# A change to a kernel

A Trainium2 kernel in raw Bass. Each change is traced through the code before it is run; then its result is given, and at the end why.

## The inputs

From the reference program:

~~~python
D_MODEL = 1024
BATCH = 1
SEQ = 256
DEPTH = 2
DEC_BATCH = 1
DEC_SEQ = 512
PAST_LEN = 128
GRID_W = 64
N_MIXERS = 2
N_RET_LAYERS = (DEPTH + 1) // 2
N_NA_LAYERS = DEPTH // 2
RET_HEADS = 4
RET_QK_DIM = D_MODEL // RET_HEADS
RET_V_DIM = 2 * D_MODEL // RET_HEADS
RET_CHUNK = 128
ROPE_THETA = 10000.0
NA_HEADS = 16
NA_HEAD_DIM = D_MODEL // NA_HEADS
NA_MAX_ROWS = 8
NA_WIN_COLS = 16
NA_Q_COLS = 16
NA_BAND_COLS = 32
N_EXPERTS = 16
EC_CAPACITY = 2
D_FF_EXPERT = D_MODEL
PLE_DIM = 256
NORM_EPS = 1e-6
kernel_name = "hybrid_retention_natten_ec_encoder"
F32 = jnp.float32
_drawn_inputs = setup_inputs
def setup_inputs(seed: int = 0) -> dict:
    key = jax.random.key(seed)
    ks = jax.random.split(key, 24)
    def nrm(k, shape, scale):
        return jax.random.normal(k, shape, F32) * scale
    def gain(k, shape):
        return 1.0 + 0.05 * jax.random.normal(k, shape, F32)
    D = D_MODEL
    base_logit = jnp.asarray(np.log(2.0 ** (5 + np.arange(RET_HEADS)) - 1.0), F32)
    return {
        "x_prompt": nrm(ks[0], (BATCH, SEQ, D), 1.0),
        "x_sample": nrm(ks[1], (DEC_BATCH, DEC_SEQ, D), 1.0),
        "p_prompt": nrm(ks[2], (DEPTH, BATCH, SEQ, PLE_DIM), 1.0),
        "p_sample": nrm(ks[3], (DEPTH, DEC_BATCH, DEC_SEQ, PLE_DIM), 1.0),
        "ret_w_in": nrm(ks[4], (N_RET_LAYERS, D, 6 * D), D ** -0.5),
        "ret_decay_logit": base_logit[None, None, :] + nrm(ks[5], (N_RET_LAYERS, 2, RET_HEADS), 0.1),
        "ret_gn_w": gain(ks[6], (N_RET_LAYERS, 2 * D)),
        "ret_w_out": nrm(ks[7], (N_RET_LAYERS, 2 * D, D), (2 * D) ** -0.5),
        "na_w_in": nrm(ks[8], (N_NA_LAYERS, D, 3 * D), D ** -0.5),
        "na_rpb": nrm(ks[9], (N_NA_LAYERS, NA_HEADS, 2 * NA_MAX_ROWS - 1, 2 * NA_WIN_COLS - 1), 0.1),
        "na_w_out": nrm(ks[10], (N_NA_LAYERS, D, D), D ** -0.5),
        "mix_norm": gain(ks[11], (DEPTH, D)),
        "ffn_norm": gain(ks[12], (DEPTH, D)),
        "ple_norm": gain(ks[13], (DEPTH, D)),
        "router_w": nrm(ks[14], (DEPTH, D, N_EXPERTS), D ** -0.5),
        "exp_w_gate": nrm(ks[15], (DEPTH, N_EXPERTS, D, D_FF_EXPERT), D ** -0.5),
        "exp_w_up": nrm(ks[16], (DEPTH, N_EXPERTS, D, D_FF_EXPERT), D ** -0.5),
        "exp_w_down": nrm(ks[17], (DEPTH, N_EXPERTS, D_FF_EXPERT, D), D_FF_EXPERT ** -0.5),
        "ple_w_up": nrm(ks[18], (DEPTH, PLE_DIM, D), PLE_DIM ** -0.5),
        "ple_w_gate": nrm(ks[19], (DEPTH, D, D), D ** -0.5),
        "final_norm": gain(ks[20], (D,)),
    }
def setup_inputs(seed=0):
    import zlib
    import numpy as np
    out = dict(_drawn_inputs(seed))
    spreads = {}
    factors = {'na_rpb': 3.38, 'ple_norm': 3.877}
    for name, (base, spread) in spreads.items():
        noise = np.random.default_rng([zlib.crc32(name.encode()), seed]).standard_normal(out[name].shape)
        drawn = base * np.exp(spread * noise) if base else spread * noise
        out[name] = __import__('jax').numpy.asarray(drawn.astype(out[name].dtype))
    for name, factor in factors.items():
        out[name] = (out[name] * factor).astype(out[name].dtype)
    return out
~~~

## The kernel

This version passes the check below. Parts that the changes do not touch are left out, as marked.

~~~python
from contextlib import ExitStack
import numpy as np
import concourse.bass as bass
from concourse import mybir
ALU = mybir.AluOpType
ACT = mybir.ActivationFunctionType
AX_X = mybir.AxisListType.X
F32 = mybir.dt.float32
F32R = mybir.dt.float32r
BF16 = mybir.dt.bfloat16
U32 = mybir.dt.uint32
P = 128
D = 1024
DT = D // P
SEQ_P, SEQ_S = 256, 512
TOK = SEQ_P + SEQ_S
TT = TOK // P
GROUPS = [(0, SEQ_P), (SEQ_P, SEQ_S)]
HALF = 512
# ... lines 20 to 23 left out
GRID_W = 64
NA_HEADS, NA_DH = 16, 64
QUAD = 4
QUADS = NA_HEADS // QUAD
ROWS_P, ROWS_S = SEQ_P // GRID_W, SEQ_S // GRID_W
COLS_P, COLS_S = P // ROWS_P, P // ROWS_S
# ... lines 30 to 32 left out
WIDE_S, WIDE_P = 3 * COLS_S, 3 * COLS_P
# ... lines 34 to 41 left out
MASKED = -1e30
MOE_USES = ["g0", "u0", "g1", "u1", "y0", "y1"]
RING = 4
NA_KEYS = [(0, 2, 0), (0, 2, 256), (2, 2, 512), (2, 3, 768), (3, 3, 768), (4, 2, 1152)]
MASK_W = 1408
def at(base, per, i):
    return base + i * per if per else base
class Plan:
# ... lines 50 to 52 left out
    def add(self, phase, keys, passes=1):
        places = [place for _, place in keys]
        local = {}
        for key, place in keys:
            local[place] = local.get(place, 0) + 1
            per = places.count(place) if passes > 1 else 0
            self.where[phase, key] = (place, self.count[place] + local[place], per)
        for place, n in local.items():
            self.count[place] += n * passes
    def get(self, phase, key, i):
        place, first, per = self.where[phase, key]
        return place, first, per, at(first, per, i)
class Chain:
    def __init__(self, eng, sem):
        self.eng, self.sem, self.base, self.local, self.i, self.per = eng, sem, 0, 0, 0, 0
    def link(self, ins):
        ins.then_inc(self.sem, 1)
        self.local += 1
        self.eng.wait_ge(self.sem, at(self.base + self.local, self.per, self.i))
    def enter(self, i, per):
        self.base += self.local
        self.local, self.i, self.per = 0, i, per
# ... lines 75 to 78 left out
def chunk_count(phase, c, i=0):
    return {"first": c + 1, "moe": at(c + 9, 12, i), "last": 12 * (EXPERTS - 1) + c - 3,
            "down": 12 * EXPERTS + c - 11}[phase]
def half_count(phase, c, i=0):
# ... lines 83 to 88 left out
    for g, (_, n) in enumerate(GROUPS):
# ... lines 90 to 100 left out
NA_DENSE = {2 * f + half: (("qk", f), (half,)) for f in range(4) for half in range(2)}
NA_DENSE.update({8: (("v", 2), (0, 1)), 9: (("v", 3), (0, 1)), 10: (("v", 4), (0,)), 11: (("v", 4), (1,)),
                 12: (("v", 5), (0,)), 13: (("v", 5), (1,))})
NA_NEXT = [("nqk", f) for f in range(4)] + [("nv", t) for t in range(2)]
# ... lines 105 to 109 left out
    for c, (steps, before) in enumerate(NA_SPLITS):
# ... lines 111 to 115 left out
def na_step(u, more):
    units = na_units()
    n = len(units)
    part = lambda k: units[k] if 0 <= k < n else None
    dense = NA_DENSE.get(u)
    if dense and not more and dense[0][0][0] == "n":
        dense = None
    before = NA_DENSE.get(u - 1)
    ready = before[0] if before and before[1][-1] == 1 and (more or before[0][0][0] != "n") else None
    return part(u), part(u - 2), part(u - 3), part(u - 4), dense, ready
def na_keys(more):
    keys = []
    for u in range(NA_STEPS):
        score, trans, out, close, dense, _ = na_step(u, more)
        if score:
            keys.append(("s", u))
        if trans:
            keys.append(("pt", u - 2))
        if out and out[1] == 0:
            keys.append(("o", out[0]))
        if close and close[1] == QUAD - 1:
# ... lines 137 to 149 stand in the diff
          na_w_in, na_rpb_padded, na_w_out, mix_norm, ffn_norm, ple_norm, router_w, exp_w_gate, exp_w_up,
          exp_w_down, ple_w_up, ple_w_gate, final_norm, rope_cos, rope_sin, row_minus_col, col_mask,
          y_prompt, y_sample):
    ctx = ExitStack()
    with ctx:
        def sb(name, shape, dt=F32):
            return ctx.enter_context(nc.sbuf_tensor(name, shape, dt))
        def sem(name):
            return ctx.enter_context(nc.semaphore(name))
        rows_normed = [nc.dram_tensor(f"rows_normed{l}", [TOK, D], F32, kind="Internal").ap() for l in range(2)]
        rows_summed = [nc.dram_tensor(f"rows_summed{l}", [TOK, D], F32, kind="Internal").ap() for l in range(2)]
        bias_s = nc.dram_tensor("bias_s", [COLS_S, NA_HEADS, RPB_A, WIDE_S], F32, kind="Internal").ap()
        bias_p = nc.dram_tensor("bias_p", [COLS_P, NA_HEADS, A_P, WIDE_P], F32, kind="Internal").ap()
# ... lines 163 to 165 left out
        def put(name, shape, at_kb, dt=F32):
            return nc.alloc_sbuf_tensor_at(name, shape, dt, offset=arena + int(at_kb * KB))
# ... lines 168 to 175 left out
        bias = put("bias", [P, QUAD, 8 * WIDE_S + 4 * WIDE_P], 176)
# ... lines 177 to 197 left out
        m_lt = [put(f"m_lt{l}", [EXPERTS, TOK], 192 + 4 * l) for l in range(2)]
        m_lg = [put(f"m_lg{l}", [P, TT, EXPERTS], 195 + 4 * l) for l in range(2)]
        m_at = [put(f"m_at{l}", [SPREAD, SEQ_S], 192 + 4 * l) for l in range(2)]
        m_af = [put(f"m_af{l}", [P, SEQ_S // P, SPREAD], 194 + 4 * l) for l in range(2)]
        e_w = [put(f"e_w{c}", [P, 2, 2048], kb, F32R) for c, kb in enumerate((16, 74, 176, 16, 32))]
        e_pt = [put(f"e_pt{k}", [P, 2, TOK], 32 + 6 * k, F32R) for k in range(2)]
# ... lines 204 to 213 stand in the diff
        ident = sb("ident", [P, P])
        ident16 = sb("ident16", [P, P], BF16)
        mask = sb("mask", [P, MASK_W], BF16)
        rw_parts = [sb(f"rw_parts{k}", [P, 2, DT, EXPERTS], F32R) for k in range(2)]
        sumsq = sb("sumsq", [P, 8])
# ... lines 219 to 233 left out
        mx = sb("mx", [P, 2])
        nmx = sb("nmx", [P, 2])
        den = sb("den", [P, 2, QUAD])
        rden = sb("rden", [P, QUAD])
        bank = [ctx.enter_context(nc.psum_tensor(f"bank{b}", [P, HALF], F32)) for b in range(8)]
        psum, slot = Plan(8), Plan(12)
# ... lines 240 to 249 left out
        def plan_ple(l):
# ... lines 251 to 258 left out
            psum.add(f"ple{l}", keys)
        def plan_inputs(l):
            psum.add(f"inputs{l}", [(("pt", j), j) for j in range(TT // 2)])
        def halves(t):
            return (0, 1) if t < TT - 1 else (1, 0)
        psum.add("norm0", norm_uses)
        psum.add("ret", psum_keys(ret_keys()), RET_HEADS)
        psum.add("norm1", norm_uses)
# ... lines 267 to 273 stand in the diff
        psum.add("naout", psum_keys([("out", t, f) for f in range(2) for t in range(TT)]))
        psum.add("norm4", norm_uses)
        plan_moe(1)
        plan_inputs(1)
        plan_ple(1)
        for l in range(2):
            slot.add(f"moe{l}", [(c, c) for c in range(12)], EXPERTS)
        chunks = {"ret": [], "ple": [], "na": [], "naout": []}
        for g, (_, n) in enumerate(GROUPS):
            nt = n // P
            chunks["ret"] += [(2, None), (2, ("qk", g, 3)), (1, None), (1, ("v", g, nt - 1)),
# ... lines 285 to 295 left out
        def plan_chunks(phase, kind, passes=1):
# ... lines 297 to 341 left out
        moe_pad = [sem(f"moe_pad{l}") for l in range(2)]
        moe_added = [sem(f"moe_added{l}") for l in range(2)]
        moe_y_free = [sem(f"moe_y_free{l}") for l in range(2)]
        resid_saved = [sem(f"resid_saved{l}") for l in range(2)]
        resid_in = [sem(f"resid_in{t}") for t in range(TT)]
# ... lines 347 to 352 stand in the diff
            if first > 1 or per:
                pe.wait_ge(bank_free[b], at(first - 1, per, i))
            return bank[b], bank_full[b]
        def filled(eng, phase, key, i=0):
            b, _, _, n = psum.get(phase, key, i)
            eng.wait_ge(bank_full[b], n)
            return bank[b], bank_free[b]
        def matmuls_done(eng, phase, key, i=0):
            b, _, _, n = psum.get(phase, key, i)
            eng.wait_ge(bank_full[b], n)
        def drained(eng, phase, key, i=0):
            b, _, _, n = psum.get(phase, key, i)
            eng.wait_ge(bank_free[b], n)
        def split_done(eng, l, phase, c, i=0):
            eng.wait_ge(moe_wl[l], chunk_count(phase, c, i))
        def parts_used(eng, l, phase, c, i=0):
            if c % 2 == 0:
                eng.wait_ge(moe_wused[l], half_count(phase, c, i))
            else:
                matmuls_done(eng, f"{phase}{l}", MOE_USES[c // 2], i)
        def hold(eng):
            eng.sem_inc(held, 1)
        def prompt_ready(eng, key, q):
# ... lines 376 to 381 stand in the diff
        def part_free(eng, phase, end_phase, c, i=0, kind=None, before=0):
            end = chunks[kind or phase][c][1]
            if end is None:
                _, first, per, _ = goes_on.get(phase, c, 0)
                eng.wait_ge(part_used, at(first - before * per, per, i))
            else:
                b, first, per, _ = psum.get(end_phase, end, 0)
                eng.wait_ge(bank_full[b], at(first - before * per, per, i))
        def piece(phase, k, n=2048):
            w = n // pieces_of(phase)
            return slice(k * w, (k + 1) * w)
        def high_of_chunk(act, phase, c, i=0, dst=None, pieces=None):
            n_dmas = chunks[phase.rstrip("01") if phase[0] in "pr" else phase][c][0]
            b, first, per, _ = raw_loads.get(phase, (c, n_dmas - 1), 0)
            for k in pieces or range(pieces_of(phase)):
                if k == 0:
                    act.wait_ge(raw_full[b], at(16 * first, 16 * per, i))
                cols = piece(phase, k)
                nc.scalar.copy((d_parts[:, b, 0, :] if dst is None else dst)[:, cols], raw[:, b, cols]).then_inc(part_h, 1)
        def low_of_chunk(dve, phase, c, i=0, dst=None, pieces=None):
            b = buffer_of(phase, c)
            high, low = (d_parts[:, b, 0, :], d_parts[:, b, 1, :]) if dst is None else dst
            for k in pieces or range(pieces_of(phase)):
                cols = piece(phase, k)
                dve.wait_ge(part_h, splits_n.get(phase, (c, k), i)[3])
# ... lines 407 to 427 left out
        def tile_rows(src, t, order):
            if not order:
                return [(src[t * P:(t + 1) * P, :], resid[:, t, :])]
            rows, cols, first, k = (ROWS_P, COLS_P, 0, t) if t < 2 else (ROWS_S, COLS_S, SEQ_P, t - 2)
# ... lines 432 to 439 left out
        def _(sp):
# ... lines 441 to 461 left out
            for c in range(len(chunks["ret"])):
                if c == 2:
# ... lines 464 to 466 left out
                    sp.dma_start(mask[:], col_mask.bitcast(BF16)).then_inc(const_in, 16)
# ... lines 468 to 488 left out
            def moe_loads(l, *before):
# ... lines 490 to 511 left out
                rows = natural_rows if l else column_rows
# ... lines 513 to 571 left out
        def _(pool):
            chain = Chain(pool, pool_step)
            gains = [mix_norm[0], ffn_norm[0], ple_norm[0], mix_norm[1], ffn_norm[1], ple_norm[1], final_norm]
            def load_gain(n):
                pool.dma_start(gain[:, n % 2, :], gains[n].rearrange("(a d) -> a d", a=1).broadcast_to([P, D]))\
                    .then_inc(gain_in[n % 2], 16)
# ... lines 578 to 596 left out
            def norm(n, l=None, order=0):
                for t in range(TT):
                    root(n, t)
                if l is not None:
                    rows = grid_rows if order else natural_rows
# ... lines 602 to 606 left out
            def mixture(l, order):
                pool.wait_ge(resid_saved[l], 16 * row_dmas(order))
                pool.wait_ge(rows_out[l], 16 * row_dmas(order))
                drained(pool, f"route{l}", "idx")
# ... lines 611 to 616 left out
                def scatter(phase, i, n, rows=m_y):
                    if phase != "down":
                        drained(pool, f"{phase}{l}", "y1", i)
                    chain.link(nc.gpsimd.tensor_copy(idx_out[:], idx_t[:, bass.ds(n, 1)]))
                    if phase == "down":
                        drained(pool, f"{phase}{l}", "y1", i)
                    hold(pool)
                    nc.gpsimd.indirect_dma_start(
                        out=rows_summed[l], out_offset=bass.IndirectOffsetOnAxis(ap=idx_out[:, :], axis=0),
                        in_=rows[:, :], in_offset=None, compute_op=ALU.add).then_inc(moe_added[l], 16)
                    pool.wait_ge(moe_added[l], at(16, 16, n))
# ... lines 628 to 647 left out
            def load_bias(q, g):
                rows, cols, table, w, lo = ((ROWS_P, COLS_P, bias_p, WIDE_P, 8 * WIDE_S),
                                            (ROWS_S, COLS_S, bias_s, WIDE_S, 0))[g]
                for r in range(rows):
                    a = rows - 1 - r
                    src = table[:, bass.ds(q * QUAD, QUAD), a:a + rows, :].rearrange("c h a w -> c h (a w)")
                    pool.dma_start(bias[r * cols:(r + 1) * cols, :, lo:lo + rows * w], src).then_inc(na_bias[g], 16)
            norm(0)
            load_gain(1)
            matmuls_done(pool, "norm0", ("t", TT - 1, 1))
            pool.dma_start(r_gn[:, :], ret_gn_w.broadcast_to([P, 2 * D])).then_inc(gn_in, 16)
            with pool.Fori(0, RET_HEADS) as h:
                chain.enter(h, TT)
                for t in range(TT):
                    pool.wait_ge(ret_var, at(t + 1, TT, h))
                    hold(pool)
                    rsqrt(mv[:, t, 1:2], 1.0, mvr[:, t:t + 1], t).then_inc(ret_rstd, 1)
                chain.leave(RET_HEADS)
# ... lines 666 to 672 stand in the diff
                load_bias(0, g)
            with pool.Fori(0, QUADS - 1) as q:
# ... lines 675 to 680 stand in the diff
        @block.scalar
        def _(act):
            def resid_wait(n, t):
                if n == 0:
                    act.wait_ge(x_in[0 if t < 2 else 1], 16)
                elif n == 1:
                    drained(act, "ret", ("out", 1, 3, 1), RET_HEADS - 1)
                elif n in (2, 5):
                    first = ROWS_P if t < 2 else ROWS_S
# ... lines 690 to 692 left out
                else:
                    drained(act, "naout", ("out", t, 1))
            def squares(n, t):
# ... lines 696 to 700 left out
                nc.scalar.activation(normed(n, t), resid[:, t, :], ACT.Square,
                                     accum_out=sumsq[:, t:t + 1]).then_inc(norm_sq[n], 1)
            def high_columns(n, t, phase, kind):
                for c in range(2):
                    b, _ = filled(act, phase, (kind, t, c))
# ... lines 706 to 714 left out
            nc.scalar.activation(lgt[:, 2, :], lgt[:, 1, :], ACT.Exp, scale=-1.0).then_inc(decay_exp, 1)
            norm(0)
            with act.Fori(0, RET_HEADS) as h:
                for g, (_, n) in enumerate(GROUPS):
# ... lines 719 to 731 left out
                    for t in range(nt):
                        b, done = filled(act, "ret", ("v", g, t), h)
                        nc.scalar.copy(r_v[:, t, :], b[:, :]).then_inc(done, 1)
                    split(5)
                    split(6)
                    def transposed(t):
                        b, _ = filled(act, "ret", ("tr", g, t), h)
# ... lines 739 to 748 left out
            nc.scalar.copy(rw_parts[0][:], rw[:]).then_inc(rw_h, 1)
            def mixture(l, order):
                for k, (a, w) in enumerate(((0, 512), (512, 256))):
                    b, done = filled(act, f"route{l}", f"lt{k}")
                    nc.scalar.copy(m_lt[l][:, a:a + w], b[0:EXPERTS, 0:w]).then_inc(done, 1)
                drained(act, f"route{l}", "logit")
                nc.scalar.activation(m_lg[l][:], m_lg[l][:], ACT.Exp).then_inc(moe_exp[l], 1)
                def high(phase, key, i, dst, c):
                    b, _ = filled(act, phase, key, i)
# ... lines 758 to 809 left out
                def output(phase, f, i, n):
                    b, done = filled(act, f"{phase}{l}", f"y{f}", i)
                    if f == 0 and phase == "down":
                        drained(act, f"last{l}", "u1")
                    elif f == 0:
                        act.wait_ge(moe_y_free[l], at(1, 1, n))
# ... lines 816 to 843 left out
                for j in range(TT // 2):
                    b, _ = filled(act, f"inputs{l}", ("pt", j))
# ... lines 846 to 848 left out
            def embedding(l):
                n, phase = 3 * l + 2, f"ple{l}"
                def up(a, z):
                    for k in range(a, z):
                        t, f = k // 2, k % 2
                        b, done = filled(act, phase, ("u", t, f))
                        nc.scalar.copy(e_us[:, t, f * HALF:(f + 1) * HALF], b[:, :]).then_inc(done, 1)
# ... lines 856 to 874 left out
                for t in range(TT):
# ... lines 876 to 878 left out
                    if l == 0 and t == TT - 1:
                        matmuls_done(act, phase, ("g", t, 1))
                        high_of_chunk(act, "na0", 0)
                    gate(t, 1)
                    if l == 0 and t == TT - 1:
                        high_of_chunk(act, "na0", 1)
# ... lines 885 to 887 left out
                        high_columns(n + 1, t - 1, phase, "T3")
                    squares(n + 1, t)
            norm(1)
            mixture(0, 0)
            embedding(0)
# ... lines 893 to 908 stand in the diff
            def attention(phase, q, i):
                n = len(na_units())
                for u in range(NA_STEPS):
                    score, trans, _, close, _, ready = na_step(u, phase == "na")
                    if ready:
                        product_out(phase, ready, q, i)
                    if trans and u % 2 == 0:
                        w = NA_KEYS[trans[0]][1] * P
                        b, done = filled(act, phase, ("pt", u - 2), i)
                        nc.scalar.copy(n_pt[:, 0, 0:w], b[:, 0:w]).then_inc(done, 1)
                    if score:
                        t, h = score
                        w = NA_KEYS[t][1] * P
                        act.wait_ge(na_max, at(u + 1, n, q))
# ... lines 923 to 928 stand in the diff
                            matmuls_done(act, phase, before, i)
                        high_of_chunk(act, ph, c, i, pieces=[k])
                    if close and close[1] == QUAD - 1:
                        t = close[0]
                        b, done = filled(act, phase, ("tr", t), i)
                        nc.scalar.copy(n_ot[:, bass.ds(q * 2, 2), t * P:(t + 1) * P],
                                       b[:, 0:2 * P].rearrange("p (f n) -> p f n", f=2)).then_inc(done, 1)
            with act.Fori(0, QUADS - 1) as q:
                attention("na", q, q)
            attention("nal", QUADS - 1, 0)
            for t in range(TT):
                drained(act, "nal", ("tr", t))
                nc.scalar.copy(xt[0][:, :, t * P:(t + 1) * P], n_ot[:, :, t * P:(t + 1) * P]).then_inc(na_th, 1)
# ... lines 942 to 948 left out
        def _(pe):
            def transposes(phase, key, srcs, i=0, w=P):
                b, full = fill(pe, phase, key, i)
# ... lines 952 to 954 left out
                last.then_inc(full, 1)
            def product(phase, key, lhs, rhs, i=0, m=P):
                b, full = fill(pe, phase, key, i)
# ... lines 958 to 960 left out
                last.then_inc(full, 1)
            def norm(n):
# ... lines 963 to 967 left out
                for c in range(2):
                    drained(pe, f"norm{n}", ("t", TT - 1, c))
            def part_products(parts, x, phase, keys, tiles, weights_stay, first, last, i=0, done=None, m=P):
                for n, key in enumerate(keys):
                    if first:
                        b, full = fill(pe, phase, key, i)
                    else:
                        b, full = bank[psum.get(phase, key, i)[0]], bank_full[psum.get(phase, key, i)[0]]
# ... lines 976 to 983 left out
                    if last:
                        ins.then_inc(full, 1)
                if not last and done is not None:
                    ins.then_inc(done, 1)
            def chunk_parts(phase, c, i=0, tiles=4, wide=HALF):
                pe.wait_ge(part_l, splits_n.get(phase, (c, pieces_of(phase) - 1), i)[3])
# ... lines 990 to 993 left out
            with pe.Fori(0, RET_HEADS) as h:
                for g, (first, n) in enumerate(GROUPS):
# ... lines 996 to 1004 left out
                    pe.wait_ge(ret_rot, at(2 * g + 2, 4, h))
# ... lines 1006 to 1012 left out
                    for t in range(nt):
                        drained(pe, "ret", ("v", g, t), h)
                        drained(pe, "ret", ("s", g, t), h)
# ... lines 1016 to 1018 left out
                    def gated(t):
                        pe.wait_ge(ret_og, at(first // P + t + 1, TT, h))
# ... lines 1021 to 1036 left out
            def mixture(l):
# ... lines 1038 to 1043 left out
                b, full = fill(pe, f"route{l}", "logit")
# ... lines 1045 to 1049 left out
                b, full = fill(pe, f"route{l}", "aff")
# ... lines 1051 to 1054 left out
                for key, src in (("gate", top_v), ("idx", top_f)):
                    b, full = fill(pe, f"route{l}", key)
                    nc.tensor.transpose(b[0:CAP, 0:SPREAD], src[:, :], ident[0:SPREAD, 0:SPREAD]).then_inc(full, 1)
                def rows(phase, e, n):
# ... lines 1059 to 1062 left out
                def product_of_parts(phase, key, lhs, i):
                    b, full = fill(pe, f"{phase}{l}", key, i)
# ... lines 1065 to 1078 left out
                def expert(phase, i, n):
                    product_of_parts(phase, "g0", m_xt, i)
                    if phase != "first":
                        for f in range(2):
                            if phase == "moe":
                                b, done, _, _ = psum.get(f"first{l}", f"u{f}", 0)
# ... lines 1085 to 1097 left out
                def rows_ready(phase, i=0):
                    for c in range(2):
                        drained(pe, f"{phase}{l}", f"x{c}", i)
# ... lines 1101 to 1112 left out
                for f in range(2):
                    drained(pe, f"last{l}", f"u{f}")
# ... lines 1115 to 1123 left out
            def embedding(l):
# ... lines 1125 to 1127 left out
                def up(a, z):
                    for k in range(a, z):
                        t, f = k // 2, k % 2
                        if f == 0:
                            drained(pe, f"inputs{l}", ("pt", t // 2))
# ... lines 1133 to 1135 left out
                pe.wait_ge(part_l, splits_n.get(phase, (0, 0), 0)[3])
# ... lines 1137 to 1140 left out
                for t in range(TT):
                    for c in range(2):
                        drained(pe, phase, ("T2", t, c))
                    for f in halves(t):
                        for half in range(2):
                            c = 1 + 2 * f + half
                            if t == 0:
                                pe.wait_ge(part_l, splits_n.get(phase, (c, 0), 0)[3])
# ... lines 1149 to 1154 left out
            def embedding_inputs(l):
                pe.wait_ge(p_in[l], 16 * (2 if l else ROWS_P + ROWS_S))
# ... lines 1157 to 1162 left out
            units = na_units()
            def dense(key, halves, phase, parts, i=0):
                kind, n = key
# ... lines 1166 to 1174 left out
            def chunk_of(key, phase, q, i):
                kind, n = key
                if kind == "qk" and n < 2:
                    pe.wait_ge(part_l, at(splits_n.get("na0", (3, 3), 0)[1], splits_n.get("na", (5, 3), 0)[2], q))
# ... lines 1179 to 1181 left out
            for t in range(2):
                for c in range(2):
                    drained(pe, "ple0", ("T3", t, c))
# ... lines 1185 to 1188 left out
            for c in range(2):
                drained(pe, "ple0", ("T3", TT - 2, c))
                drained(pe, "tail3", ("T3", TT - 1, c))
            def attention(phase, q, i):
                for u in range(NA_STEPS):
                    score, trans, out, close, product_now, _ = na_step(u, phase == "na")
                    if u == 0:
                        prompt_ready(pe, ("nqk", 3), q)
                    if u == 3:
                        prompt_ready(pe, ("nv", 1), q)
                    if u == 2 * QUAD:
                        dense(*product_now, phase, chunk_of(product_now[0], phase, q, i), i)
# ... lines 1201 to 1213 stand in the diff
                        transposes(phase, ("pt", v),
                                   [n_p[:, v % 2, k * P:(k + 1) * P] for k in range(NA_KEYS[trans[0]][1])], i)
                    if out:
                        v = u - 3
                        t, h = out
                        k0, nk, _ = NA_KEYS[t]
                        if h == 0:
                            o_bank, o_full = fill(pe, phase, ("o", t), i)
                            if t >= 2:
                                drained(pe, phase, ("v", k0 + nk - 1), i)
                        drained(pe, phase, ("pt", v), i)
                        for k in range(nk):
# ... lines 1226 to 1230 left out
                    if close and close[1] == QUAD - 1:
                        t = close[0]
                        drained(pe, phase, ("o", t), i)
# ... lines 1234 to 1252 left out
        def _(dve):
# ... lines 1254 to 1264 left out
            def low_columns(n, t, phase, kind):
                for c in range(2):
# ... lines 1267 to 1269 left out
                    v.tensor_tensor(xt[1][at_tile], b[:, :].rearrange("p (f n) -> p f n", f=4),
                                    xt[0][at_tile].bitcast(F32), ALU.subtract).then_inc(done, 1)
# ... lines 1272 to 1293 left out
            with dve.Fori(0, RET_HEADS) as h:
                chain.enter(h, 2 + 2 * 6 + TT)
                for g, (first, n) in enumerate(GROUPS):
# ... lines 1297 to 1301 left out
                    if g == 0:
# ... lines 1303 to 1308 left out
                        v.tensor_tensor(r_strip[:, :], a, b2, ALU.subtract).then_inc(strip_arg, 1)
                        dve.wait_ge(strip_arg, h + 1)
                    for j in range(2):
# ... lines 1312 to 1314 left out
                        v.tensor_tensor(t2, b[:, 0:n], sin_t[:, 0:n], ALU.mult).then_inc(done, 1)
# ... lines 1316 to 1371 left out
            def mixture(l, order):
# ... lines 1373 to 1387 left out
                if order:
                    chain.link(v.tensor_copy(m_at[l][:, :], b[0:SPREAD, :]))
                    for g, (e0, n) in enumerate(((0, SEQ_P), (SAMPLE0, SEQ_S))):
                        rows, cols = ((ROWS_P, COLS_P), (ROWS_S, COLS_S))[g]
# ... lines 1392 to 1414 left out
                def low(phase, key, i, parts, c, count):
# ... lines 1416 to 1418 left out
                    v.tensor_tensor(parts[1][:, k, 0:CAP], b[:, 0:4 * CAP].rearrange("p (f n) -> p f n", f=4),
                                    parts[0][:, k, 0:CAP].bitcast(F32), ALU.subtract).then_inc(done, 1)
                def splits(phase, i, *cs):
                    for c in cs:
                        dve.wait_ge(moe_wh[l], chunk_count(phase, c, i))
                        k = c % 12
                        v.tensor_tensor(w_parts[k % RING][:, 1, :], wt[:, k // 2, k % 2 * 2048:k % 2 * 2048 + 2048],
                                        w_parts[k % RING][:, 0, :].bitcast(F32), ALU.subtract).then_inc(moe_wl[l], 1)
                def hidden(phase, f, i):
                    drained(dve, f"{phase}{l}", f"g{f}", i)
# ... lines 1429 to 1466 left out
            def embedding_weights(l):
                low_of(l, 0)
                for j in range(TT // 2):
# ... lines 1470 to 1472 left out
                    v.tensor_tensor(e_pt[1][:, :, s_t], b[:, :].rearrange("p (f n) -> p f n", f=2),
                                    e_pt[0][:, :, s_t].bitcast(F32), ALU.subtract).then_inc(done, 1)
            def embedding(l):
                n, phase = 3 * l + 2, f"ple{l}"
                def gated(t, k):
                    f, u = halves(t)[k], 2 * t + k
                    cols = slice(f * HALF, (f + 1) * HALF)
                    drained(dve, phase, ("u", t, f))
                    drained(dve, phase, ("g", t, f))
                    v.tensor_tensor(e_us[:, t, cols], e_sig[:, k, :], e_us[:, t, cols], ALU.mult).then_inc(ple_gated[l], 1)
# ... lines 1483 to 1492 left out
                for t in range(TT):
# ... lines 1494 to 1499 left out
                    if l == 0 and t == TT - 1:
                        low_of_chunk(dve, "na0", 1)
# ... lines 1502 to 1507 left out
            mixture(0, 0)
            embedding_weights(0)
            embedding(0)
            units = na_units()
# ... lines 1512 to 1529 stand in the diff
                    if ready:
                        product_out(phase, ready, i)
                    if close and close[1] == QUAD - 1:
                        t = close[0]
                        b, done = filled(dve, phase, ("o", t), i)
                        chain.link(v.reciprocal(rden[:], den[:, t % 2, :]))
                        v.tensor_tensor(n_o[:, t % 2, :].rearrange("p (h d) -> p h d", h=QUAD),
                                        b[:, 0:256].rearrange("p (h d) -> p h d", h=QUAD),
                                        rden[:].rearrange("p (h a) -> p h a", a=1).broadcast_to([P, QUAD, NA_DH]),
                                        ALU.mult).then_inc(done, 1)
                    for ph, c, k, _ in na_pieces(u - 1, phase == "na"):
                        low_of_chunk(dve, ph, c, i, pieces=[k])
# ... lines 1542 to 1571 stand in the diff
            for t in range(TT):
                dve.wait_ge(na_th, t + 1)
                s_t = slice(t * P, (t + 1) * P)
                v.tensor_tensor(xt[1][:, :, s_t], n_ot[:, :, s_t], xt[0][:, :, s_t].bitcast(F32), ALU.subtract)\
                    .then_inc(na_tl, 1)
            for f in range(2):
# ... lines 1578 to 1580 left out
                for t in range(TT):
                    b, done = filled(dve, "naout", ("out", t, f))
                    r = resid[:, t, f * HALF:(f + 1) * HALF]
                    v.tensor_tensor(r, r, b[:, :], ALU.add).then_inc(done, 1)
# ... lines 1585 to 1588 left out
def shape_constants():
# ... lines 1590 to 1599 left out
    mask = np.concatenate([window(ROWS_P, COLS_P, 0, 0, 2), window(ROWS_P, COLS_P, 1, 0, 2),
# ... lines 1601 to 1620 left out
    for name, rows in (("y_prompt", SEQ_P), ("y_sample", SEQ_S)):
        args.append(nc.dram_tensor(name, (1, rows, D), F32, kind="ExternalOutput").ap())
# ... lines 1623 to 1625 left out
~~~

## The check

Each version is built for the chip and then run in the instruction-level simulator with its race detector on. The run must end, and the outputs must be finite and agree with the reference within bounds. A version can fail by a data race, a semaphore race, a deadlock, NaN or inf, wrong values, a read of memory that it has not written, or a refusal by the build. The simulator fills memory that was never written with NaN and refuses most reads of bytes that still belong to an earlier tile. The race detector takes semaphore waits and drains, with what follows from them, as order. Queue order serves between TensorE's matmuls and transposes, except in the row-tile case below; on another engine it does not order a compute instruction's write after an earlier compute instruction's read, whatever the distance. It also counts as data races, when nothing orders them, two engines on one PSUM bank and 32-partition quadrant, reads included; two matmuls from different row tiles of one tiling mode into one bank and quadrant; and two Pool instructions in which different Q7 cores both read or both write the same 16 partitions, the cores being counted from each operand's start partition. A wait on an engine's compute instruction covers its earlier compute instructions. Most reads of SBUF or PSUM bytes last written under another tensor's name are refused, padding included.

## Change 1, to the kernel above

~~~diff
--- before.py
+++ after.py
@@ -137,13 +137,14 @@
             keys.append(("tr", close[0]))
         if dense and dense[1][0] == 0:
             keys.append(dense[0])
-    place = {"s": [0, 1], "pt": [2, 3], "o": [4, 5], "tr": [6]}
+    place = {"s": [0, 1], "pt": [2, 3], "o": [4, 5], "tr": [4, 5]}
     seen = {}
     out = []
     for k in keys:
-        n = seen.get(k[0], 0)
-        seen[k[0]] = n + 1
-        banks = place.get(k[0], [7])
+        kind = k[0] if k[0] in place else "dense"
+        n = seen.get(kind, 0)
+        seen[kind] = n + 1
+        banks = place.get(kind, [6, 7])
         out.append((k, banks[n % len(banks)]))
     return out
 def build(nc, x_prompt, x_sample, p_prompt, p_sample, ret_w_in, ret_decay_logit, ret_gn_w, ret_w_out,
@@ -204,10 +205,11 @@
         e_p = put("e_p", [P, TT, PLE], 44)
         e_us = put("e_us", [P, TT, D], 50)
         e_sig = put("e_sig", [P, 2, HALF], 90)
-        n_qk = put("n_qk", [P, 4, TOK], 48)
+        n_qk = [put(f"n_qk{k}", [P, 4, TOK], kb, F32R) for k, kb in enumerate((48, 188))]
         n_v = put("n_v", [P, TT, 256], 60)
         n_ot = put("n_ot", [P, DT, TOK], 66)
         n_s = put("n_s", [P, 2, 3 * P], 90)
+        n_b = put("n_b", [P, 2, 3 * P], 93)
         n_p = put("n_p", [P, 2, 3 * P], 168)
         n_pt = put("n_pt", [P, 2, 3 * P], 171)
         n_o = put("n_o", [P, 2, 256], 174)
@@ -267,7 +269,7 @@
         plan_moe(0)
         plan_inputs(0)
         plan_ple(0)
-        psum.add("na0", [(k, 7) for k in NA_NEXT])
+        psum.add("na0", [(k, 6 + n % 2) for n, k in enumerate(NA_NEXT)])
         psum.add("tail3", [(("T3", TT - 1, c), 4 + c) for c in range(2)])
         psum.add("na", na_keys(True), QUADS - 1)
         psum.add("nal", na_keys(False))
@@ -347,6 +349,7 @@
         p_in = [sem(f"p_in{l}") for l in range(2)]
         ple_add = [sem(f"ple_add{l}") for l in range(2)]
         ple_gated = [sem(f"ple_gated{l}") for l in range(2)]
+        na_high, na_mask = sem("na_high"), sem("na_mask")
         na_bias, na_max, na_exp = [sem(f"na_bias{g}") for g in range(2)], sem("na_max"), sem("na_exp")
         def fill(pe, phase, key, i=0):
             b, first, per, _ = psum.get(phase, key, i)
@@ -376,6 +379,10 @@
             per = psum.get("na", key, 0)[2]
             b, first, _, _ = psum.get("na0", key, 0)
             eng.wait_ge(bank_free[b], at(first, per, q))
+        def high_count(phase, key, i):
+            kind, k = key
+            first = {"na0": 0, "na": 4 if kind == "qk" else 8, "nal": 4 + 8 * (QUADS - 1)}[phase]
+            return at(first + k + 1, 8 if phase == "na" else 0, i)
         def raw_free(eng, phase, c, i=0):
             _, _, _, n = splits_n.get(phase, (c, pieces_of(phase) - 1), i)
             eng.wait_ge(part_l, n)
@@ -666,7 +673,6 @@
             norm(1, 0, 0)
             mixture(0, 0)
             embedding(0)
-            load_gain(4)
             pool.wait_ge(bias_table, 16 * (COLS_S + COLS_P))
             matmuls_done(pool, "ple0", ("g", TT - 1, 0))
             for g in range(2):
@@ -675,6 +681,8 @@
                 for g, last_unit in enumerate((2 * QUAD - 1, TT * QUAD - 1)):
                     drained(pool, "na", ("s", last_unit), q)
                     load_bias(q + 1, g)
+            matmuls_done(pool, "nal", ("s", TT * QUAD - 1))
+            load_gain(4)
             norm(4, 1, 1)
             mixture(1, 1)
             embedding(1)
@@ -893,16 +901,20 @@
             def product_out(phase, key, q, i=0):
                 kind, k = key
                 a, w = (0, SEQ_P) if kind[0] == "n" else (SEQ_P, SEQ_S)
-                if kind[-1] == "k" and k < 2:
-                    b, done = filled(act, phase, key, i)
-                    nc.scalar.mul(n_qk[:, k, a:a + w], b[:, 0:w], NA_DH ** -0.5).then_inc(done, 1)
+                if kind[-1] == "k":
+                    b, _ = filled(act, phase, key, i)
+                    if k < 2:
+                        nc.scalar.mul(n_qk[0][:, k, a:a + w], b[:, 0:w], NA_DH ** -0.5).then_inc(na_high, 1)
+                    else:
+                        nc.scalar.copy(n_qk[0][:, k, a:a + w], b[:, 0:w]).then_inc(na_high, 1)
                 elif kind[-1] == "v" and k % 2 == 0:
                     b, done = filled(act, phase, key, i)
                     nc.scalar.copy(n_v[:, k, :], b[:, 0:256]).then_inc(done, 1)
             for f in range(2):
                 product_out("na0", ("nqk", f), 0)
             high_of_chunk(act, "na0", 2)
-            matmuls_done(act, "na0", ("nqk", 3))
+            for f in range(2, 4):
+                product_out("na0", ("nqk", f), 0)
             high_of_chunk(act, "na0", 3)
             high_columns(3, TT - 1, "tail3", "T3")
             product_out("na0", ("nv", 0), 0)
@@ -923,6 +935,7 @@
                         if u >= 2:
                             matmuls_done(act, phase, ("pt", u - 2), i)
                         nc.scalar.activation(n_p[:, u % 2, 0:w], n_s[:, u % 2, 0:w], ACT.Exp, bias=nmx[:, u % 2:u % 2 + 1],
+                                             scale=-1.0,
                                              accum_out=den[:, t % 2, h:h + 1]).then_inc(na_exp, 1)
                     for ph, c, k, before in na_pieces(u, phase == "na"):
                         if k == 0:
@@ -1201,13 +1214,14 @@
                         drained(pe, phase, ("qk", 3), i)
                     if score:
                         t, h = score
-                        k0, nk, m0 = NA_KEYS[t]
+                        k0, nk, _ = NA_KEYS[t]
                         b, full = fill(pe, phase, ("s", u), i)
                         a = h % 2 * NA_DH
-                        nc.tensor.matmul(b[:, 0:nk * P], ident16[:, :], mask[:, m0:m0 + nk * P], start=True, stop=False)
-                        nc.tensor.matmul(b[:, 0:nk * P], n_qk[a:a + NA_DH, h // 2, t * P:(t + 1) * P],
-                                         n_qk[a:a + NA_DH, 2 + h // 2, k0 * P:(k0 + nk) * P],
-                                         start=False, stop=True).then_inc(full, 1)
+                        for qk, kk in ((0, 0), (1, 0), (0, 1)):
+                            last = nc.tensor.matmul(b[:, 0:nk * P], n_qk[qk][a:a + NA_DH, h // 2, t * P:(t + 1) * P],
+                                                    n_qk[kk][a:a + NA_DH, 2 + h // 2, k0 * P:(k0 + nk) * P],
+                                                    start=(qk == kk == 0), stop=(kk == 1))
+                        last.then_inc(full, 1)
                     if trans:
                         v = u - 2
                         pe.wait_ge(na_exp, at(v + 1, len(units), q))
@@ -1512,18 +1526,40 @@
             def product_out(phase, key, i=0):
                 kind, k = key
                 a, w = (0, SEQ_P) if kind[0] == "n" else (SEQ_P, SEQ_S)
-                if kind[-1] == "k" and k >= 2:
+                if kind[-1] == "k":
                     b, done = filled(dve, phase, key, i)
-                    v.tensor_copy(n_qk[:, k, a:a + w], b[:, 0:w]).then_inc(done, 1)
+                    dve.wait_ge(na_high, high_count(phase, key, i))
+                    high, low = (x[:, k, a:a + w] for x in n_qk)
+                    if k < 2:
+                        v.scalar_tensor_tensor(out=low, in0=b[:, 0:w], scalar=NA_DH ** -0.5, in1=high.bitcast(F32),
+                                               op0=ALU.mult, op1=ALU.subtract).then_inc(done, 1)
+                    else:
+                        v.tensor_tensor(low, b[:, 0:w], high.bitcast(F32), ALU.subtract).then_inc(done, 1)
                 elif kind[-1] == "v" and k % 2 == 1:
                     b, done = filled(dve, phase, key, i)
                     v.tensor_copy(n_v[:, k, :], b[:, 0:256]).then_inc(done, 1)
+            for f in range(2):
+                product_out("na0", ("nqk", f))
             low_of_chunk(dve, "na0", 2)
             for f in range(2, 4):
                 product_out("na0", ("nqk", f))
             low_of_chunk(dve, "na0", 3)
             low_columns(3, TT - 1, "tail3", "T3")
             product_out("na0", ("nv", 1))
+            def masked(u, q):
+                t, h = units[u]
+                g = int(t >= 2)
+                if h == 0 and t in (0, 2):
+                    n_dmas = (ROWS_P, ROWS_S)[g]
+                    dve.wait_ge(na_bias[g], at(16 * n_dmas, 16 * n_dmas, q))
+                k0, nk, m0 = NA_KEYS[t]
+                rows, cols, wide_, lo = ((ROWS_P, COLS_P, WIDE_P, 8 * WIDE_S),
+                                         (ROWS_S, COLS_S, WIDE_S, 0))[g]
+                bb = bias[:, h, lo:lo + rows * wide_].rearrange("p (r k c) -> p k r c", r=rows, c=cols)
+                rel = k0 - t + 1
+                by_row = lambda x: x.rearrange("p (k r c) -> p k r c", k=nk, c=cols)
+                v.tensor_tensor(by_row(n_b[:, u % 2, 0:nk * P]), by_row(mask[:, m0:m0 + nk * P]), bb[:, rel:rel + nk],
+                                ALU.add).then_inc(na_mask, 1)
             def attention(phase, q, i):
                 for u in range(NA_STEPS):
                     score, trans, _, close, _, ready = na_step(u, phase == "na")
@@ -1542,30 +1578,24 @@
                     if score:
                         t, h = score
                         g = int(t >= 2)
-                        if h == 0 and t in (0, 2):
-                            n_dmas = (ROWS_P, ROWS_S)[g]
-                            dve.wait_ge(na_bias[g], at(16 * n_dmas, 16 * n_dmas, q))
-                        k0, nk, _ = NA_KEYS[t]
-                        rows, cols, wide_, lo = ((ROWS_P, COLS_P, WIDE_P, 8 * WIDE_S),
-                                                 (ROWS_S, COLS_S, WIDE_S, 0))[g]
-                        bb = bias[:, h, lo:lo + rows * wide_].rearrange("p (r k c) -> p k r c", r=rows, c=cols)
-                        rel = k0 - t + 1
+                        if u == 0:
+                            masked(u, q)
+                        w = NA_KEYS[t][1] * P
                         b, done = filled(dve, phase, ("s", u), i)
                         if u >= 2:
                             dve.wait_ge(na_exp, at(u - 1, len(units), q))
-                        scored = n_s[:, u % 2, 0:nk * P].rearrange("p (k r c) -> p k r c", k=nk, c=cols)
-                        scores = b[:, 0:nk * P].rearrange("p (k r c) -> p k r c", k=nk, c=cols)
-                        v.tensor_tensor(scored, scores, bb[:, rel:rel + nk], ALU.add).then_inc(done, 1)
-                        drained(dve, phase, ("s", u), i)
-                        chain.link(v.tensor_reduce(mx[:, u % 2:u % 2 + 1], n_s[:, u % 2, 0:nk * P], AX_X, ALU.max))
-                        v.tensor_scalar(nmx[:, u % 2:u % 2 + 1], mx[:, u % 2:u % 2 + 1], -1.0, None, ALU.mult)\
-                            .then_inc(na_max, 1)
+                        dve.wait_ge(na_mask, at(u + 1, len(units), q))
+                        v.tensor_tensor_reduce(out=n_s[:, u % 2, 0:w], in0=b[:, 0:w], in1=n_b[:, u % 2, 0:w], scale=-1.0,
+                                               scalar=-3 * MASKED, op0=ALU.add, op1=ALU.min,
+                                               accum_out=nmx[:, u % 2:u % 2 + 1]).then_inc(na_max, 1)
+                        if u + 1 < len(units):
+                            masked(u + 1, q)
                     if trans and u % 2 == 1:
                         w = NA_KEYS[trans[0]][1] * P
                         b, done = filled(dve, phase, ("pt", u - 2), i)
                         v.tensor_copy(n_pt[:, 1, 0:w], b[:, 0:w]).then_inc(done, 1)
             with dve.Fori(0, QUADS - 1) as q:
-                chain.enter(q, len(units) + TT)
+                chain.enter(q, TT)
                 attention("na", q, q)
                 chain.leave(QUADS - 1)
             attention("nal", QUADS - 1, 0)
~~~

### Trace

1. The hunks, in order.
 - `na_keys`: "tr" moves from bank 6 to banks 4 and 5, shared with "o"; all dense keys share one counter over banks 6 and 7.
 - `n_qk` becomes two F32R buffers at 48 and 188; `n_b` is added at 93.
 - `na0` keys alternate over banks 6 and 7.
 - New semaphores `na_high`, `na_mask`; new helper `high_count`.
 - Pool: `load_gain(4)` moves behind the last "s" matmul of `nal`.
 - ACT `product_out`: writes the high part of all four qk keys and increments `na_high`. The Exp gets `scale=-1.0`.
 - PE: the mask matmul goes; three products of parts form a score.
 - DVE `product_out`: writes the low parts. `masked` builds mask plus bias in `n_b`.
 - DVE scores: one `tensor_tensor_reduce` replaces add, max and negate; the chain count per pass becomes `TT`.

2. Space of the new buffers. `n_qk[1]` holds 4 * 768 * 4 = 12288 bytes, so it spans 188 to 200. `bias` has 4 * (8 * 48 + 4 * 96) * 4 = 12288 bytes and spans 176 to 188, so the two touch without overlap. `n_b` holds 2 * 384 * 4 = 3072 bytes, 93 to 96, directly after `n_s` at 90 to 93. Its first KiB overlaps `e_sig` (90 to 94), whose printed DVE reader ends with `.then_inc(ple_gated[l], 1)` in the earlier embedding. `m_lt`, `m_at` and `m_af` under `n_qk[1]` belong to the mixtures before and after. The remaining tenants are in left-out lines, and nothing printed collides here.

3. Do "tr" and "o" on one bank block each other? "o" for tile t takes bank 4 + t % 2, and so does "tr". At u = 7, `out` is unit 4, so o1 goes to bank 5; `close` is unit 3, so tr0 goes to bank 4. PE waits `drained(pe, phase, ("o", t), i)` before the transposes of t. DVE frees "o" after the rden product and ACT frees "tr" with its copy. The key order per bank is o0, tr0, o2, tr2 and so on, matching the issue order. This closes.

4. Does `prompt_ready` still name the right bank? In "na" the dense keys are four "qk", four "v" and six `NA_NEXT`, so the next keys start at dense index 8, even. Key n of `NA_NEXT` lands on 6 + n % 2, equal to its bank in "na0". Each of banks 6 and 7 gets 7 dense keys per pass, so `per` is 7 on both. `at(first, per, q)` remains valid.

5. `na_high` by hand. "na0" gives 1 to 4. In pass q = 0 the sample "qk" keys wait for 5 to 8 and the "nqk" keys for 9 to 12; with 8 per pass, q = 2 gives 21 to 24 and 25 to 28. "nal" waits for 4 + 24 + 1 to 32. ACT increments once per key in that order. The bank is freed by DVE: `.then_inc(done, 1)` follows both low products, and DVE waited for `na_high` first, so ACT's read of the same bank and quadrant is over before DVE reads. That pairing closes too.

6. Legality of the operands. The low product has one PSUM input and one SBUF input on VectorE, which the Trainium skill allows (at most one tensor input from PSUM). `tensor_tensor_reduce` likewise reads `b` in PSUM and `n_b` in SBUF. The score matmuls read partitions 0-63 or 64-127 as different row tiles; consecutive units have alternating h parity and alternating banks 0 and 1, so a bank keeps one row tile.

7. Is `n_b` rewritten too early? At u = 1, `masked(2, q)` writes slot 0, which the reduce of unit 0 read. The DVE queue was: masked(0), reduce 0, masked(1), then at u = 1 `dve.wait_ge(na_mask, at(u + 1, ...))`, that is na_mask >= 2. That value comes from masked(1), issued after reduce 0, and a wait on an engine's compute instruction covers its earlier compute instructions. Reduce 0 is finished before masked(2). The suspicion closes, and the same argument repeats for every u.

8. `nmx` and `n_s` slots. From u = 2 DVE waits `na_exp` at u - 1, so Exp of unit u - 2 has finished with the slot. Signs: the output is -(score + mask), the minimum of it is the negated maximum, and Exp with scale -1 and bias nmx gives exp(score - max). This is consistent.

9. Who frees the score banks? The keys on banks 0 and 1 in "na" are only "s". The removed block had `v.tensor_tensor(scored, scores, bb[:, rel:rel + nk], ALU.add).then_inc(done, 1)`, followed by `drained(dve, phase, ("s", u), i)`. Here `done` is `bank_free[b]`. The new block still takes `b, done = filled(dve, phase, ("s", u), i)`, but its only instruction on the bank ends with `accum_out=nmx[:, u % 2:u % 2 + 1]).then_inc(na_max, 1)`. `masked` increments `na_mask`. No line of the new block uses `done`.

10. Does any other engine increment `bank_free[0]` for an "s" key? ACT's score part waits for `na_max` and its Exp increments `na_exp`; it reads `n_s`, not the bank. Pool only waits, with `drained(pool, "na", ("s", last_unit), q)`. Since the count worked before with the DVE increment, no hidden line supplied a second one for the same key.

11. Run the first trips, q = 0. Let N0 and N1 be the uses of banks 0 and 1 before "na". s0 has first = N0 + 1, and PE waits for bank_free[0] >= N0, which holds. s1 waits for bank_free[1] >= N1, which holds. DVE reduces both, raising `na_max` to 2, and both free counts stay at N0 and N1. At u = 2, s2 has first = N0 + 2 and `fill` executes `pe.wait_ge(bank_free[b], at(first - 1, per, i))`, that is bank_free[0] >= N0 + 1. The value is N0.

12. Can something later on another queue raise it? DVE at u = 2 waits in `filled` for s2, which PE cannot issue. ACT then waits for `na_max` 3. Pool waits for the last prompt unit's bank, or sits before it. Every queue stops, and PE's wait can never be met on any schedule.

13. The remaining places. `load_gain(4)` stands behind `matmuls_done(pool, "nal", ("s", TT * QUAD - 1))`, which is unreachable after this stop but sound in itself. `chain.enter(q, TT)` matches the one remaining link per tile, the reciprocal; the links of the removed `tensor_reduce` are gone from the count.

14. Weighing: the parts of qk, the bank moves and the mask buffer trace clean, and no race was found in the printed lines before unit 2. The missing increment of the score bank's free semaphore is certain and is met at the third score of the first pass. The forecast is a hang.

Verdict before the run: it deadlocks (chance of passing: 3 in 100).

### Result

The version deadlocked.

~~~text
DeadlockException: Deadlock detected!
simulate(): machine quiescent with 12 timeline(s) still parked — deadlock:
  Core 0: PE waits for ACT, ACT waits for PE.
  The program has branches, so an instruction said to be still to come may never run.
  Core 0: PE is stuck at I-5317 (Matmult, kernel.py:1221): bank_free0 (Sem108) is 56 and must be >= 57. ACT I-2508 (TensorCopy, kernel.py:761) would add 1, but comes 276 instructions after I-2012, where ACT is stuck; 14 more instructions would add to it.
  Core 0: ACT is stuck at I-2012 (TensorCopy, kernel.py:930): bank_full2 (Sem102) is 52 and must be >= 53. PE I-5327 (Matmult, kernel.py:967) would add 1, but comes 6 instructions after I-5317, where PE is stuck; 38 more instructions would add to it.
  Core 0: DVE is stuck at I-9219 (EventSemaphore, just before kernel.py:1588): bank_full0 (Sem100) is 57 and must be >= 58. PE I-5276 (Matmult, kernel.py:1221) adds 1 on each pass of its loop, and PE is stuck in that loop at I-5317; 38 more instructions would add to it.
  Core 0: PL is stuck at I-10412 (FusedRegOps, just before kernel.py:661): bank_free1 (Sem109) is 56 and must be >= 60. AC
~~~

## Trying a fix

Steps 9 to 11 found it: bank_free0 stands at 56, and PE's third score needs 57. The reduce must increment `done`; ACT can take that count through `drained`, because the same instruction writes `n_s` and `nmx`. `na_max` then has no printed use.

~~~diff
--- before.py
+++ after.py
@@ -932,5 +932,5 @@
                         t, h = score
                         w = NA_KEYS[t][1] * P
-                        act.wait_ge(na_max, at(u + 1, n, q))
+                        drained(act, phase, ("s", u), i)
                         if u >= 2:
                             matmuls_done(act, phase, ("pt", u - 2), i)
@@ -1588,5 +1588,5 @@
                         v.tensor_tensor_reduce(out=n_s[:, u % 2, 0:w], in0=b[:, 0:w], in1=n_b[:, u % 2, 0:w], scale=-1.0,
                                                scalar=-3 * MASKED, op0=ALU.add, op1=ALU.min,
-                                               accum_out=nmx[:, u % 2:u % 2 + 1]).then_inc(na_max, 1)
+                                               accum_out=nmx[:, u % 2:u % 2 + 1]).then_inc(done, 1)
                         if u + 1 < len(units):
                             masked(u + 1, q)
~~~

Each score again frees its bank once, so PE passes the third score and Pool's bias waits can be met. ACT's count is that of the reduce itself, and the next increment of that bank follows PE's wait on it, so no semaphore race arises. The risk is a left-out use of `na_max`, or a fault after unit 2 that the stop hid, such as a left-out tenant under `n_b` or `n_qk[1]`. Passing is likelier than not. Chance of passing: 80 in 100.

The patched version passed the check.

The pass confirms that the score banks' release was the fault the check met, and that nothing hidden behind it fails there; the patched version was not run on a chip. The patch cures the fault: the reduce now frees its bank, and ACT takes that same count. It gives up no part of the change; `na_max` stays declared without a printed use. The change's hunks were tested only together.

## Why change 1 failed

The rule is the code's own: `fill` demands one release for every earlier use of a bank, so each key needs exactly one increment of `bank_free[b]`, ordered after the last read of the bank for that key. Before the change the add gave it with `.then_inc(done, 1)`, and PE and Pool both relied on that count. A chip would hang too (not run): the Trainium skill's page on debugging hangs names unsatisfiable semaphore waits as a cause.

The trace in hindsight. Steps 9 to 11 decided it: the missing use of `done`, then the third score meeting N0 + 1. Step 12 is false in "ACT then waits for `na_max` 3": at u = 2 the `trans` copy precedes the score, so ACT stops on `bank_full2`, as reported. Step 2 is false in "The remaining tenants are in left-out lines": `m_lg` and `e_w[2]` are printed too, and `e_w[2]` at 176 holds 2 * 2048 * 4 = 16384 bytes, spans 176 to 192 and so overlaps `n_qk[1]` from 188. That overlap also stands in the patched version, which the check accepted. Step 4 rested on the left-out placing of the `NA_NEXT` keys.

To carry over. When an instruction that carries a PSUM bank's release is fused, replaced or removed, check that the new code still increments that bank's free semaphore once for each use, after the last read, and run the fill count to the bank's first reuse.
